# A change to a kernel

A Trainium2 kernel in raw Bass. Each change is traced through the code before it is run; then its result is given, and at the end why.

## The inputs

From the reference program:

~~~python
D_MODEL = 1024
BATCH = 1
SEQ = 1024
DEPTH = 1
CHUNK = 64
N_META = 16
Q_BLOCK = 128
NEG_INF = -1e30
RMS_EPS = 1e-6
ROPE_BASE = 10000.0
MLA_HEADS = 8
MLA_Q_LORA = 256
MLA_KV_LORA = 128
MLA_NOPE = 64
MLA_ROPE = 32
MLA_V = 64
DSA_HEADS = 8
DSA_HEAD_DIM = 64
IDX_HEADS = 8
IDX_DIM = 64
K_SEL_MAX = 256
REL_BUCKETS = 32
REL_MAX_DIST = 128
N_GROUPS = 4
EXPERTS_PER_GROUP = 8
N_EXPERTS = N_GROUPS * EXPERTS_PER_GROUP
TOP_K_EXPERTS = 2
D_EXPERT = 256
MOE_BLOCK = 128
IN_SPLITS = (
    MLA_Q_LORA,
    MLA_KV_LORA,
    MLA_ROPE,
    DSA_HEADS * DSA_HEAD_DIM,
    DSA_HEADS * DSA_HEAD_DIM,
    DSA_HEADS * DSA_HEAD_DIM,
    IDX_HEADS * IDX_DIM,
    IDX_DIM,
    IDX_HEADS,
    D_MODEL,
    D_MODEL,
)
IN_COLS = (MLA_Q_LORA + MLA_KV_LORA + MLA_ROPE + 3 * DSA_HEADS * DSA_HEAD_DIM
           + IDX_HEADS * IDX_DIM + IDX_DIM + IDX_HEADS + 2 * D_MODEL)
kernel_name = "hybrid_mla_dsa_hmoe_chunk_causal"
_drawn_inputs = setup_inputs
def setup_inputs(seed: int = 0) -> dict:
    key = jax.random.key(seed)
    ks = jax.random.split(key, 24)
    f32 = jnp.float32
    nrm = lambda k, shape, fan: jax.random.normal(k, shape, f32) * (fan ** -0.5)
    gain = lambda k, shape: 1.0 + 0.05 * jax.random.normal(k, shape, f32)
    H_A_OUT = MLA_HEADS * MLA_V
    H_B_OUT = DSA_HEADS * DSA_HEAD_DIM
    return {
        "x": jax.random.normal(ks[0], (BATCH, SEQ, D_MODEL), f32),
        "meta_tokens": jax.random.normal(ks[1], (N_META, D_MODEL), f32),
        "norm_mix_g": gain(ks[2], (DEPTH, D_MODEL)),
        "w_in": nrm(ks[3], (DEPTH, D_MODEL, IN_COLS), D_MODEL),
        "mla_cq_norm_g": gain(ks[4], (DEPTH, MLA_Q_LORA)),
        "mla_ckv_norm_g": gain(ks[5], (DEPTH, MLA_KV_LORA)),
        "w_mla_uq": nrm(ks[6], (DEPTH, MLA_Q_LORA, MLA_HEADS * (MLA_NOPE + MLA_ROPE)), MLA_Q_LORA),
        "w_mla_ukv": nrm(ks[7], (DEPTH, MLA_KV_LORA, MLA_HEADS * (MLA_NOPE + MLA_V)), MLA_KV_LORA),
        "w_branch_a": nrm(ks[8], (DEPTH, H_A_OUT, D_MODEL), H_A_OUT),
        "w_branch_b": nrm(ks[9], (DEPTH, H_B_OUT, D_MODEL), H_B_OUT),
        "w_out": nrm(ks[10], (DEPTH, D_MODEL, D_MODEL), D_MODEL),
        "rel_bias": 0.5 * jax.random.normal(ks[11], (REL_BUCKETS, DSA_HEADS), f32),
        "norm_ffn_g": gain(ks[12], (DEPTH, D_MODEL)),
        "w_router_group": nrm(ks[13], (DEPTH, D_MODEL, N_GROUPS), D_MODEL),
        "b_router_group": 0.01 * jax.random.normal(ks[14], (DEPTH, N_GROUPS), f32),
        "w_router_expert": nrm(ks[15], (DEPTH, D_MODEL, N_EXPERTS), D_MODEL),
        "b_router_expert": 0.01 * jax.random.normal(ks[16], (DEPTH, N_EXPERTS), f32),
        "w_exp_gate": nrm(ks[17], (DEPTH, N_EXPERTS, D_MODEL, D_EXPERT), D_MODEL),
        "w_exp_up": nrm(ks[18], (DEPTH, N_EXPERTS, D_MODEL, D_EXPERT), D_MODEL),
        "w_exp_down": nrm(ks[19], (DEPTH, N_EXPERTS, D_EXPERT, D_MODEL), D_EXPERT),
        "norm_final_g": gain(ks[20], (D_MODEL,)),
    }
def setup_inputs(seed=0):
    import zlib
    import numpy as np
    out = dict(_drawn_inputs(seed))
    spreads = {}
    factors = {'mla_cq_norm_g': 3.721,
     'mla_ckv_norm_g': 3.914,
     'b_router_group': 13.826,
     'b_router_expert': 13.754,
     'rel_bias': 3.605}
    for name, (base, spread) in spreads.items():
        noise = np.random.default_rng([zlib.crc32(name.encode()), seed]).standard_normal(out[name].shape)
        drawn = base * np.exp(spread * noise) if base else spread * noise
        out[name] = __import__('jax').numpy.asarray(drawn.astype(out[name].dtype))
    for name, factor in factors.items():
        out[name] = (out[name] * factor).astype(out[name].dtype)
    return out
~~~

## The kernel

This version passes the check below. Parts that the changes do not touch are left out, as marked.

~~~python
from contextlib import ExitStack
import numpy as np
import concourse.bass as bass
from concourse import mybir
ALU = mybir.AluOpType
ACT = mybir.ActivationFunctionType
AX = mybir.AxisListType
F32 = mybir.dt.float32
F32R = mybir.dt.float32r
BF16 = mybir.dt.bfloat16
I32 = mybir.dt.int32
P = 128
D = 1024
T = 1024
META = 16
L = META + T
KT = D // P
NB = T // P
EPS = 1e-6
NEG = -1e30
QL, KVL, ROPE, NOPE, VD = 256, 128, 32, 64, 64
H = 8
HD = 64
QKD = NOPE + ROPE
KSEL = 256
NG, EPG, NE, FE = 4, 8, 32, 256
BUCKETS, MAXD = 32, 128
C_LR, C_QB, C_KB, C_VB, C_QI, C_KI, C_WI, C_GA, C_GB = 0, 416, 928, 1440, 1952, 2464, 2528, 2536, 3560
# ... lines 29 to 35 stand in the diff
K_ID, K_U, K_IOTA, K_DM, K_P, K_D4, K_D8, K_TH = 0, 128, 256, 384, 448, 449, 453, 461
K_COS, K_SIN, K_W = 468, 468 + 9 * 16, 468 + 2 * 9 * 16
def constants():
    c = np.zeros((P, K_W), np.float32)
    c[:, K_ID:K_ID + P] = np.eye(P)
    c[:, K_U:K_U + P] = np.triu(np.ones((P, P)), 1)
    c[:, K_IOTA:K_IOTA + P] = np.arange(P)
    c[:P // 2, K_DM:K_DM + 64] = NEG
# ... lines 44 to 49 left out
    ang = np.arange(L, dtype=np.float32)[:, None] * inv[None, :].astype(np.float32)
    for at, table in ((K_COS, np.cos(ang)), (K_SIN, np.sin(ang))):
# ... lines 52 to 55 left out
    rel = np.arange(REL) - (L - 1)
# ... lines 57 to 64 left out
def hybrid_layer(nc, a, out):
    ctx = ExitStack()
    with ctx:
        base = (nc.sbuf_base if isinstance(nc.sbuf_base, int) else nc.sbuf_base()) + 31 & ~31
        def at(name, shape, dt, off):
            return nc.alloc_sbuf_tensor_at(name, shape, dt, offset=base + off)
        in_use = []
        def sem(name):
            in_use.append(nc.alloc_semaphore(name=name))
            return in_use[-1]
# ... lines 75 to 91 left out
        flat = ps[:, :, :].rearrange("p b n -> p (b n)")
# ... lines 93 to 107 left out
        R_H, R_Q, R_K, R_V = 12288, 12288 + 33280, 12288 + 33280 + 32768, 12288 + 2 * 33280 + 32768
        R_M = R_V + 18432
        R_S = R_M + 9472
        R_W = R_S + 18944
        R_X = R_W + 33280
# ... lines 113 to 146 left out
        Va = at("Va", [P, 9, H * VD], F32, R_V)
        mask = at("mask", [P, OFF[NB]], BF16, R_M)
        score = at("score", [P, OFF[NB]], F32, R_S)
        block = nc.Block
        xb = [at(f"xb{k}", [P, D], F32, R_X + 4096 * k) for k in range(4)]
        sqj = at("sqj", [P, D], F32, R_X + 16384)
        xn = [at(f"xn{k}", [P, D], F32, R_S + 4096 * k) for k in range(2)]
        gmixb = at("gmixb", [P, D], F32, R_S + 8192)
        hot = at("hot", [BUCKETS, REL], F32, R_S + 12288)
        rb32 = at("rb32", [BUCKETS, H], F32, R_S + 16960)
        wiT = at("wiT", [P, L], F32, R_M)
        relf = at("relf", [H, REL], F32, R_M + 4160)
        Qi2 = at("Qi2", [P, H, T], F32R, R_I)
        KiHi = at("KiHi", [P, L], F32R, R_I + 32768)
        KiLo = at("KiLo", [P, L], F32R, R_I + 32768 + 4160)
        rt = [at(f"rt{k}", [P, L], F32, R_X + 4160 * k) for k in range(4)]
        stage = [at(f"stage{k}", [P, 512], F32, R_I + 41088 + 2048 * k) for k in range(4)]
        assert R_I + 41088 + 8192 <= R_M
        kw_raw, kw_rest = (at(nm, [P, KT, 72], dt, R_I + 41088) for nm, dt in (("kw_raw", F32), ("kw_rest", F32R)))
        kw_lead = at("kw_lead", [P, KT, 72], F32R, R_I + 41088 + 2304)
        g_raw, g_rest, g_lead = ([at(f"g_{nm}{k}", [P, KT, 256], dt, R_W + 16384 * k + off) for k in range(2)]
                                 for nm, dt, off in (("raw", F32, 0), ("rest", F32R, 0), ("lead", F32R, 8192)))
        eqm = at("eqm", [P, L], F32, R_I)
        cum = at("cum", [P, L], F32, R_I + 4160)
        one = at("one", [P, L], F32, R_I + 8320)
        lr_raw, lr_rest = (at(nm, [P, KT, LR], dt, R_I + 12480) for nm, dt in (("lr_raw", F32), ("lr_rest", F32R)))
        lr_lead = at("lr_lead", [P, KT, LR], F32R, R_I + 12480 + 13312)
        cqT = at("cqT", [P, 2, T], F32, R_X)
        ckvT = at("ckvT", [P, L], F32, R_X + 8192)
        krT = at("krT", [P, L], F32, R_X + 12352)
        lrn = [at(f"lrn{k}", [P, LR], F32, R_X + 16512 + 1664 * k) for k in range(2)]
        rtmp = at("rtmp", [P, 4, H, 16], F32, R_OT)
        lrj = at("lrj", [P, QL], F32, R_OT + 2048)
# ... lines 180 to 185 stand in the diff
        KH = [at(f"KH{k}", [P, L], F32R, R_H + 16640 + 4160 * k) for k in range(2)]
        KL = [at(f"KL{k}", [P, L], F32R, R_H + 16640 + 8320 + 4160 * k) for k in range(2)]
        DONE_FL = 3 + (NB - 1) * 6 + NB
        candf = cand[:, :].bitcast(F32)
        first = 1
        nsel = NB - first
        rows = [P] * NB + [META]
# ... lines 193 to 196 left out
        scale_a = float((NOPE + ROPE) ** -0.5)
# ... lines 198 to 202 left out
        halves = [(META, META + 512), (META + 512, L)]
        thirds = [(0, 352), (352, 704), (704, L)]
        jobs = ([("gate", p, t, c) for p in range(2, 10) for t in range(2) for c in halves]
                + [("v", p, t, (P * t, min(L, P * (t + 1)))) for p in (10, 11) for t in range(9)]
                + [("q", p, t, c) for p in (12, 13) for t in range(2) for c in halves]
                + [("k", p, t, c) for p in (14, 15) for t in range(2) for c in thirds])
        last_job = {p: n for n, (_, p, _, _) in enumerate(jobs)}
        first_job = {p: n for n, (_, p, _, _) in reversed(list(enumerate(jobs)))}
# ... lines 211 to 219 left out
        item_of = {item: q for q, item in enumerate(items)}
# ... lines 221 to 233 left out
        def copies(u, n):
            return sum(kind == "k" or m % 2 == u for m, (kind, _, _) in enumerate(kv_jobs[:n + 1]))
        (s_con, s_gain, s_gb, s_sq, s_nh, s_var, s_rstd, s_xn, s_tr, s_hh, s_hl, s_cb, s_rel, s_relp, s_relc,
         s_rels, s_reld) = map(sem, ["s_con", "s_gain", "s_gb", "s_sq", "s_nh", "s_var", "s_rstd", "s_xn", "s_tr", "s_hh",
                             "s_hl", "s_cb", "s_rel", "s_relp", "s_relc", "s_rels", "s_reld"])
        s_xs = [sem(f"s_x{k}") for k in range(4)]
        s_gws = [sem(f"s_gw{k}") for k in range(2)]
        s_kww, s_kwh, s_kwl, s_wh, s_wl, s_lrw, s_lrh, s_lrl = map(
            sem, ["s_kww", "s_kwh", "s_kwl", "s_wh", "s_wl", "s_lrw", "s_lrh", "s_lrl"])
# ... lines 243 to 248 stand in the diff
        s_qp, s_qn, s_qc, s_qt, s_qea, s_qed, s_kv, s_kva, s_kvd, s_h0, s_h1 = map(
            sem, ["s_qp", "s_qn", "s_qc", "s_qt", "s_qea", "s_qed", "s_kv", "s_kva", "s_kvd", "s_h0", "s_h1"])
        def count(dve, i, thr, op):
            return dve.tensor_scalar(mask[:, OFF[i]:OFF[i + 1]], score[:, OFF[i]:OFF[i + 1]], thr, 0.0,
                                     op, ALU.add, accum_out=cnt[:, i:i + 1])
        def search(dve, done, k, turns):
            per = nsel + 4
# ... lines 256 to 273 left out
        with block() as blk:
            @blk.sync
            def _(sp):
# ... lines 277 to 306 left out
                for n, (kind, p, t, (lo, hi)) in enumerate(jobs):
# ... lines 308 to 318 left out
                    else:
                        dst, src = vb_d[lo:hi, 256 * (p - 10):256 * (p - 9)], src[0:hi - lo, 0:256]
                    sp.dma_start(dst, src).then_inc(s_gds[n % 4], 16)
                    if n == last_job[p]:
                        if p + 2 < NP:
                            piece_in(p + 2)
                        elif p == NP - 2:
                            sp.dma_start(wuq[:, :, :], a["w_mla_uq"][0].rearrange("(k p) c -> p k c", p=P)
                                         ).then_inc(s_uw, 16)
                            ukv = a["w_mla_ukv"][0].rearrange("c (h n) -> c h n", h=H)
                            for k, w in enumerate((wuk, wuv)):
                                sp.dma_start(w[:, :].rearrange("p (h n) -> p h n", h=H),
                                             ukv[:, :, 64 * k:64 * (k + 1)]).then_inc(s_uw, 16)
                sp.wait_ge(s_reld, 16)
            @blk.tensor
            def _(pe):
                def transposes(b):
                    r = rows[b]
                    pe.wait_ge(s_xn, b + 1)
                    for half in range(2):
                        n = 2 * b + half
                        if n >= 4:
# ... lines 341 to 350 left out
                def idx_job(n, rows_between):
# ... lines 352 to 356 left out
                    if kind == "q":
                        pe.wait_ge(s_wl, p + 1)
                        rows_out, (lo, hi) = P, halves[part]
                        wl, wr_, c = g_lead[p], g_rest[p], slice(P * t, P * (t + 1))
                    else:
                        pe.wait_ge(s_kwl, 1)
                        rows_out, (lo, hi) = 72, thirds[part]
                        wl, wr_, c = kw_lead, kw_rest, slice(0, 72)
# ... lines 365 to 372 left out
                def job(q, n, ks):
                    kind, p, t, (lo, hi) = jobs[n]
                    bank = item_bank(q)
# ... lines 376 to 394 left out
                def latents(q, b):
                    r, own = rows[b], slice(cols[b], cols[b] + rows[b])
# ... lines 397 to 402 left out
                def latent_rows(q, b):
                    r, bank = rows[b], item_bank(q)
# ... lines 405 to 408 left out
                    pe.transpose(ps[0:96, bank, 384:384 + r], krx[b % 2][0:r, :], ident[0:r, 0:r]).then_inc(s_gj, 1)
# ... lines 410 to 425 left out
                for n, (i, h) in enumerate(steps):
# ... lines 427 to 429 left out
                    for part, keys in enumerate((KiHi, KiLo)):
                        for lo, hi in chunks(WID[i])[1]:
                            mm = pe.matmul(flat[:, o + lo:o + hi], Qi2[:, h, P * i:P * (i + 1)],
# ... lines 433 to 438 left out
                for q in range(EARLY, NI):
                    kind, n = items[q]
                    if kind == "job":
                        job(q, n, range(KT))
                    elif kind == "lr":
                        latents(q, n)
                    else:
# ... lines 446 to 451 stand in the diff
                    for h in range(H):
                        mm = pe.transpose(ps[0:QKD, 2 * (b % 2) + h // 4, P * (h % 4):P * (h % 4 + 1)],
# ... lines 454 to 472 stand in the diff
                        pe.wait_ge(s_kvd, copies(1, n - 4))
# ... lines 474 to 485 stand in the diff
                src = ps[0:QKD, 2 * (b % 2) + 1, :].rearrange("p (h n) -> p h n", h=4)
                dve.tensor_scalar(QTa[0:QKD, 4:8, P * b:P * (b + 1)], src, scale_a, None,
                                  ALU.mult).then_inc(s_qed, 1)
            def kv_copy(copy, u, n, done):
                kind, i, part = kv_jobs[n]
                bank = ps[:, 4 + n % 4, :]
                if kind == "k":
                    lo, hi = THIRD[part]
                    copy(KTa[0:NOPE, i + u, lo:hi], bank[NOPE * u:NOPE * (u + 1), 0:hi - lo]).then_inc(done, 1)
                elif n % 2 == u:
                    r = min(P, L - P * i)
                    copy(Va[0:r, i, :], bank[0:r, :]).then_inc(done, 1)
            @blk.scalar
            def _(act):
                def lead(p):
# ... lines 501 to 503 left out
                    act.copy(g_lead[p % 2][:, :, :], g_raw[p % 2][:, :, :]).then_inc(s_wh, 1)
                def rows_lead(b):
                    r = rows[b]
                    for half in range(2):
# ... lines 508 to 510 left out
                        act.copy(hHi[:, 4 * half:4 * half + 4, cols[b]:cols[b] + r], src).then_inc(s_hh, 1)
                def idx_out(n):
                    kind, p, t, part = idx_jobs[n]
                    act.wait_ge(s_ij, n + 1)
                    bank = ps[:, 4 + n % 4, :]
                    if kind == "q":
                        for u in range(2):
                            act.copy(Qi2[64 * u:64 * (u + 1), 4 * p + 2 * t + u, 512 * part:512 * (part + 1)],
                                     bank[64 * u:64 * (u + 1), :]).then_inc(s_ie, 1)
                    else:
                        lo, hi = thirds[part]
                        act.copy(wiT[64:72, lo:hi], bank[64:72, 0:hi - lo]).then_inc(s_wp, 1)
                        for u in range(2):
                            act.copy(KiHi[64 * u:64 * (u + 1), lo:hi], bank[0:64, 0:hi - lo]).then_inc(s_ie, 1)
                def job_out(q, n):
# ... lines 526 to 534 left out
                    elif kind == "k":
                        act.copy(dst, src).then_inc(s_ge, 1)
                    else:
                        act.copy(stage[n % 4][0:hi - lo, 0:256], ps[0:hi - lo, item_bank(q), 0:256]).then_inc(s_ge, 1)
                    if n == first_job[p] + 1 and 3 <= p < NP - 1:
                        lead(p + 1)
                def latents_out(q, b):
                    r = rows[b]
                    bank = ps[0:r, item_bank(q), :]
# ... lines 544 to 546 left out
                    act.copy(lrn[b % 2][0:r, :], bank[:, 0:LR]).then_inc(s_lsq, 1)
# ... lines 548 to 552 left out
                    else:
                        act.copy(ss[0:r, 2 * b:2 * b + 1], con[0:r, 0:1]).then_inc(s_lsq, 1)
# ... lines 555 to 559 left out
                def latent_rows_out(q, b):
                    r, bank = rows[b], ps[:, item_bank(q), :]
                    act.wait_ge(s_gj, q + 1)
                    if b < NB:
                        for k in range(2):
                            act.activation(cqT[:, k, P * b:P * (b + 1)], bank[:, P * k:P * (k + 1)], ACT.Copy,
                                           scale=gcq[:, k:k + 1]).then_inc(s_lc, 1)
                    act.activation(ckvT[:, cols[b]:cols[b] + r], bank[:, 256:256 + r], ACT.Copy,
                                   scale=gckv[:, 0:1]).then_inc(s_lc, 1)
                    act.copy(krT[NOPE:QKD, cols[b]:cols[b] + r], bank[NOPE:QKD, 384:384 + r]).then_inc(s_ge, 1)
                for b in range(9):
# ... lines 571 to 575 left out
                    if b == 0:
                        act.wait_ge(s_relp, 3)
                        act.copy(relf[:, :], flat[0:H, 4 * 512:4 * 512 + REL]).then_inc(s_relc, 1)
# ... lines 579 to 584 left out
                    if b == 6:
                        lead(1)
                rows_lead(8)
                act.wait_ge(s_kww, 16)
                act.copy(kw_lead[:, :, :], kw_raw[:, :, :]).then_inc(s_kwh, 1)
                for n in range(len(idx_jobs)):
                    idx_out(n)
                lead(2)
                act.wait_ge(s_rels, 16)
                act.dma_start(rel_d, rel_s.unsqueeze(1).to_broadcast([H, P, REL])).then_inc(s_reld, 16)
                for n, (i, h) in enumerate(steps):
# ... lines 596 to 599 left out
                    act.activation(rt[n % 4][:, 0:WID[i]], flat[:, o:o + WID[i]], ACT.Relu).then_inc(s_re, 1)
                    if n == 12:
                        lead(3)
# ... lines 603 to 606 left out
                for q in range(EARLY, NI):
                    kind, n = items[q]
                    if kind == "job":
                        job_out(q, n)
                        if n == EARLY + 1:
                            act.wait_ge(s_lrw, 16)
                            act.copy(lr_lead[:, :, :], lr_raw[:, :, :]).then_inc(s_lrh, 1)
                    elif kind == "lr":
                        latents_out(q, n)
# ... lines 616 to 627 stand in the diff
                for n in range(len(kv_jobs)):
                    act.wait_ge(s_kv, n + 1)
                    kv_copy(act.copy, 0, n, s_kva)
                    if n == 2:
                        act.wait_ge(s_qea, NB)
                        act.copy(q_lead[0][0:QKD, :], QTa[0:QKD, 0, :]).then_inc(s_h0, 1)
                    if n == 4:
                        act.wait_ge(s_kva, 3)
                        act.copy(KH[0][0:NOPE, :], KTa[0:NOPE, 0, :]).then_inc(s_h0, 1)
            @blk.gpsimd
            def _(pool):
                def rest(p):
                    pool.wait_ge(s_wh, p + 1)
                    pool.tensor_tensor(g_rest[p % 2][:, :, :], g_raw[p % 2][:, :, :],
                                       g_lead[p % 2][:, :, :].bitcast(F32), ALU.subtract).then_inc(s_wl, 1)
                chain = [0]
                def link(ins):
                    chain[0] += 1
                    ins.then_inc(s_lsc, 1)
                def linked():
                    pool.wait_ge(s_lsc, chain[0])
                def latents_norm(b):
                    r, x = rows[b], lrn[b % 2]
                    pool.wait_ge(s_lsq, 3 * (b + 1))
                    for k, n in enumerate((QL, KVL)):
# ... lines 653 to 678 left out
                for k in range(2):
                    link(pool.memset(krx[k][:, 0:NOPE], 0.0))
# ... lines 681 to 690 left out
                pool.tensor_tensor(kw_rest[:, :, :], kw_raw[:, :, :], kw_lead[:, :, :].bitcast(F32),
                                   ALU.subtract).then_inc(s_kwl, 1)
                rest(4)
                pool.wait_ge(s_lrh, 1)
                pool.tensor_tensor(lr_rest[:, :, :], lr_raw[:, :, :], lr_lead[:, :, :].bitcast(F32),
                                   ALU.subtract).then_inc(s_lrl, 1)
                at_job = {b: jobs[LATE + b][1] for b in range(9)}
                p = 5
                for b in range(9):
                    while p < NP and p <= at_job[b] + 1:
                        rest(p)
                        p += 1
                    latents_norm(b)
# ... lines 704 to 709 stand in the diff
                    r = rows[b]
                    for half in range(2):
                        n = 2 * b + half
                        dve.wait_ge(s_hh, n + 1)
                        src = ps[:, n % 4, :].rearrange("p (k n) -> p k n", k=4)[:, :, 0:r]
                        own = (slice(4 * half, 4 * half + 4), slice(cols[b], cols[b] + r))
                        dve.tensor_tensor(hLo[:, own[0], own[1]], src, hHi[:, own[0], own[1]].bitcast(F32),
                                          ALU.subtract).then_inc(s_hl, 1)
                def rest(p):
                    dve.wait_ge(s_wh, p + 1)
                    dve.tensor_tensor(g_rest[p % 2][:, :, :], g_raw[p % 2][:, :, :],
                                      g_lead[p % 2][:, :, :].bitcast(F32), ALU.subtract).then_inc(s_wl, 1)
# ... lines 722 to 741 left out
                for n, (kind, p, t, part) in enumerate(idx_jobs):
                    bank = ps[:, 4 + n % 4, :]
                    dve.wait_ge(s_ie, 2 * (n + 1))
                    if kind == "q":
                        for u in range(2):
                            c, j = slice(512 * part, 512 * (part + 1)), 4 * p + 2 * t + u
                            lead = Qi2[64 * u:64 * (u + 1), j, c].bitcast(F32)
                            dve.tensor_tensor(Qi2[64 * (1 - u):64 * (2 - u), j, c],
                                              bank[64 * u:64 * (u + 1), :], lead, ALU.subtract).then_inc(s_il, 1)
                    else:
                        lo, hi = thirds[part]
                        for u in range(2):
                            dve.tensor_tensor(KiLo[64 * u:64 * (u + 1), lo:hi], bank[0:64, 0:hi - lo],
                                              KiHi[0:64, lo:hi].bitcast(F32), ALU.subtract).then_inc(s_il, 1)
# ... lines 756 to 791 left out
                dve.memset(one[:, :], 1.0).then_inc(s_fl, 1)
                dve.memset(mask[:, 0:OFF[first]], 0.0).then_inc(s_fl, 1)
                for i in range(first, NB):
                    count(dve, i, candf[:, i:i + 1], ALU.is_gt).then_inc(s_fl, 1)
                k = 2 + nsel
                dve.wait_ge(s_fl, k)
                dve.tensor_scalar(need[:, first:NB], cnt[:, first:NB], -1.0, float(KSEL), ALU.mult,
                                  ALU.add).then_inc(s_fl, 1)
                k += 1
                dve.wait_ge(s_fl, k)
                for i in range(first, NB):
                    s, w, thr = score[:, OFF[i]:OFF[i + 1]], WID[i], candf[:, i:i + 1]
                    dve.tensor_scalar(eqm[:, 0:w], s, thr, None, ALU.is_equal).then_inc(s_fl, 1)
                    dve.wait_ge(s_fl, k + 1)
                    dve.tensor_tensor_scan(cum[:, 0:w], one[:, 0:w], eqm[:, 0:w], 0.0, ALU.mult,
                                           ALU.add).then_inc(s_fl, 1)
                    dve.wait_ge(s_fl, k + 2)
                    dve.scalar_tensor_tensor(eqm[:, 0:w], cum[:, 0:w], need[:, i:i + 1], eqm[:, 0:w],
                                             ALU.is_le, ALU.mult).then_inc(s_fl, 1)
                    dve.wait_ge(s_fl, k + 3)
                    dve.scalar_tensor_tensor(cum[:, 0:w], s, thr, eqm[:, 0:w], ALU.is_gt,
                                             ALU.add).then_inc(s_fl, 1)
                    dve.wait_ge(s_fl, k + 4)
                    dve.tensor_scalar(mask[:, OFF[i]:OFF[i + 1]], cum[:, 0:w], -1.0, -NEG, ALU.add,
                                      ALU.mult).then_inc(s_fl, 1)
                    k += 5
                dve.wait_ge(s_fl, k)
                for i in range(NB):
                    dve.memset(mask[0:64, OFF[i + 1] - 64:OFF[i + 1]], NEG).then_inc(s_fl, 1)
                assert k + NB == DONE_FL
                chain = [0]
                def link(ins):
                    chain[0] += 1
                    ins.then_inc(s_qc, 1)
                def linked():
                    dve.wait_ge(s_qc, chain[0])
                def rotate(x1, x2, o1, o2, c, s, t):
                    link(dve.tensor_tensor(t[0], x1, c, ALU.mult))
                    link(dve.tensor_tensor(t[1], x2, s, ALU.mult))
                    link(dve.tensor_tensor(t[2], x1, s, ALU.mult))
                    link(dve.tensor_tensor(t[3], x2, c, ALU.mult))
                    linked()
# ... lines 834 to 850 stand in the diff
                    rotate(q[:, :, 64:80], q[:, :, 80:96], qtok[b % 2][:, :, 64:80],
                           qtok[b % 2][:, :, 80:96], c, s, t)
                    linked()
# ... lines 854 to 859 stand in the diff
                for n in range(len(kv_jobs)):
                    dve.wait_ge(s_kv, n + 1)
                    kv_copy(dve.tensor_copy, 1, n, s_kvd)
                    if n == 4:
                        dve.wait_ge(s_h0, 3)
                        dve.tensor_tensor(q_rest[0][0:QKD, :], QTa[0:QKD, 0, :], q_lead[0][0:QKD, :].bitcast(F32),
                                          ALU.subtract).then_inc(s_h1, 1)
                    if n == 7:
                        dve.wait_ge(s_h0, 4)
                        dve.tensor_tensor(KL[0][0:NOPE, :], KTa[0:NOPE, 0, :], KH[0][0:NOPE, :].bitcast(F32),
                                          ALU.subtract).then_inc(s_h1, 1)
        VS = [at(f"VS{k}", [P, 9, 2 * VD], F32R, R_W + 16384 + 7168 + 4608 * k) for k in range(2)]
        px_lo = [at(f"px{i}", [P, P * (i + 2)], F32, R_W + 16384 + 512 * ((0, 2, 5, 9)[i])) for i in range(4)]
        px_hi = [[at(f"px{nm}{i}", [P, P * (i + 2)], F32, home + 512 * (0, 6, 13, 21)[i - 4]) for i in range(4, NB)]
                 for nm, home in (("a", R_S), ("b", R_H))]
        RING = 4
        pH = [at(f"pH{k}", [P, 512], F32R, R_X + 4096 * k) for k in range(RING)]
        pL = [at(f"pL{k}", [P, 512], F32R, R_X + 4096 * k + 2048) for k in range(RING)]
        oT = [at(f"oT{k}", [P, 512], F32, R_X + 4096 * RING + 2048 * k) for k in range(2)]
        otmp = [at(f"otmp{k}", [P, 4, VD], F32, R_S + 16384 + 1024 * k) for k in range(2)]
        OaT = at("OaT", [P, 4, T], F32, R_W)
        ObT = at("ObT", [P, 4, T], F32, R_S)
        KR = [at(f"KR{k}", [P, L], F32, R_K + 4160 * k) for k in range(2)]
        QR = [at(f"QR{k}", [P, T], F32, R_K + 8320 + 4096 * k) for k in range(2)]
        QS = [at(f"QS{k}", [P, T], F32R, R_Q + 4096 * k) for k in range(2)]
        sbias = [at(f"sbias{k}", [P, L], F32, R_V + 4160 * k) for k in range(2)]
        tb = [at(f"tb{k}", [P, L], F32, (R_Q + 8192, R_V + 8320)[k]) for k in range(2)]
        VR = [at(f"VR{k}", [P, 9, HD], F32, (R_Q + 12352, R_V + 12480)[k]) for k in range(2)]
        wbr = [at(f"wbr{k}", [P, 2, 4, 256], F32, R_K + 16640 + 8192 * k) for k in range(2)]
        def load_branch_weights(sp, piece, done):
            for br, name in enumerate(("w_branch_a", "w_branch_b")):
                sp.dma_start(wbr[piece % 2][:, br, :, :], a[name][0].rearrange("(k p) c -> p k c", p=P)
                             [:, :, 256 * piece:256 * (piece + 1)]).then_inc(done, 16)
        s_qr, s_kr, s_vd, s_tb = ([sem(f"s_{nm}{k}") for k in range(2)] for nm in ("qr", "kr", "vd", "tb"))
        s_wb = sem("s_wb")
# ... lines 895 to 937 left out
        for k in range(len(turns)):
            shut = any(w - 1 <= k <= w + 2 for w in WIDE)
            bank = min((n for n in last_on if not (n == 2 and shut)), key=last_on.get)
# ... lines 941 to 951 left out
        (s_qk, s_mx, s_ml, s_ex, s_t, s_ld, s_rs, s_pv, s_ot, s_qa, s_rc, s_om, s_oe, s_z, s_vz, s_hl, s_hr, s_vl,
         s_vr) = map(sem, ["s_qk", "s_mx", "s_ml", "s_ex", "s_t", "s_ld", "s_rs", "s_pv", "s_ot", "s_qa", "s_rc",
                           "s_om", "s_oe", "s_z", "s_vz", "s_hs", "s_hr", "s_vl", "s_vr"])
        with block() as blk:
            @blk.sync
            def _(sp):
                for h in range(H):
# ... lines 959 to 978 left out
                    sp.dma_start(VR[k][0:META, 8, :], vb_d[T:L, c]).then_inc(s_vd[k], 16)
# ... lines 980 to 984 left out
            def _(pe):
                def qk(g):
                    s, i = g // 4, block_of(g)
                    hh = s // 2
                    if g % 8 == 0:
                        if hh == 0:
                            pe.wait_ge(s_h1, 4)
# ... lines 992 to 1000 left out
                    o, w, own = scores(g), WID[i], slice(P * i, P * (i + 1))
                    _, parts = chunks(w)
# ... lines 1003 to 1030 left out
                def turn(k):
# ... lines 1032 to 1047 left out
                    bank = bank_of(k)
# ... lines 1049 to 1080 left out
            def _(act):
# ... lines 1082 to 1094 left out
                for k in range(len(turns)):
                    kind, s, t = turns[k]
                    if kind == "p":
# ... lines 1098 to 1101 left out
                        act.copy(pH[n % RING][:, lo:512], bank_of(k)[:, lo:512]).then_inc(s_ld, 1)
                    for before in pv_after[k]:
# ... lines 1104 to 1109 left out
                        act.copy(oT[done % 2][:, :], ps[:, 7, :]).then_inc(s_ot, 1)
                    if kind == "o":
                        act.wait_ge(s_t, k + 1)
                        to, j = (ObT, s // 4 - 4) if sparse(s) else (OaT, s // 4)
                        act.copy(to[:, j, 512 * (s % 2):512 * (s % 2 + 1)], bank_of(k)).then_inc(s_oe, 1)
# ... lines 1115 to 1117 left out
            def _(dve):
# ... lines 1119 to 1150 left out
                for k in range(len(turns)):
# ... lines 1152 to 1154 left out
                    if kind == "p":
# ... lines 1156 to 1163 left out
                        dve.tensor_tensor(pL[n % RING][:, lo:512], bank_of(k)[:, lo:512],
                                          pH[n % RING][:, lo:512].bitcast(F32), ALU.subtract).then_inc(s_rs, 1)
# ... lines 1166 to 1174 left out
            def _(pool):
# ... lines 1176 to 1186 left out
                def values(hh):
                    if hh >= 2:
                        pool.wait_ge(s_pv, p_no[last_tile(2 * (hh - 2) + 1)] + 1)
                    if hh < H:
                        raw = Va[:, :, VD * hh:VD * (hh + 1)]
                    else:
                        pool.wait_ge(s_vd[hh % 2], 32 * ((hh - H) // 2 + 1))
                        raw = VR[hh % 2][:, :, :]
                    to = VS[hh % 2]
                    pool.tensor_copy(to[:, 0:8, 0:VD], raw[:, 0:8, :]).then_inc(s_vl, 1)
                    pool.tensor_copy(to[0:META, 8, 0:VD], raw[0:META, 8, :]).then_inc(s_vl, 1)
                    pool.wait_ge(s_vl, 2 * (hh + 1))
                    pool.tensor_tensor(to[:, 0:8, VD:2 * VD], raw[:, 0:8, :], to[:, 0:8, 0:VD].bitcast(F32),
                                       ALU.subtract).then_inc(s_vr, 1)
                    pool.tensor_tensor(to[0:META, 8, VD:2 * VD], raw[0:META, 8, :], to[0:META, 8, 0:VD].bitcast(F32),
                                       ALU.subtract).then_inc(s_vr, 1)
                def queries(hh):
                    k = hh % 2
                    if hh < H:
                        pool.tensor_copy(q_lead[k][0:QKD, :], QTa[0:QKD, hh, :]).then_inc(s_hl, 1)
                        pool.wait_ge(s_hl, 2 * hh - 1)
                        pool.tensor_tensor(q_rest[k][0:QKD, :], QTa[0:QKD, hh, :], q_lead[k][0:QKD, :].bitcast(F32),
                                           ALU.subtract).then_inc(s_hr, 1)
                    else:
# ... lines 1211 to 1213 left out
                        pool.tensor_tensor(QS[k][64:128, :], QR[k][64:128, :], QS[k][64:128, :].bitcast(F32),
                                           ALU.subtract).then_inc(s_hr, 1)
                        pool.wait_ge(s_hr, 2 * hh - 1)
                def keys(hh):
                    k = hh % 2
                    if hh < H:
                        rows_k, raw = NOPE, KTa[0:NOPE, hh, :]
                    else:
                        pool.wait_ge(s_kr[k], 32 * ((hh - H) // 2 + 1))
                        rows_k, raw = P, KR[k][:, :]
                    pool.tensor_copy(KH[k][0:rows_k, :], raw).then_inc(s_hl, 1)
                    pool.wait_ge(s_hl, 2 * hh)
                    pool.tensor_tensor(KL[k][0:rows_k, :], raw, KH[k][0:rows_k, :].bitcast(F32),
                                       ALU.subtract).then_inc(s_hr, 1)
# ... lines 1228 to 1254 left out
        s_ow, s_ol = sem("s_ow"), sem("s_ol")
        def wo_leading(act, n):
            half, lo, hi = wo_part[n]
            act.copy(wo_lead[n][:, :, :], wo[half][:, :, lo:hi]).then_inc(s_ow, 1)
        def wo_remainder(dve, n):
            half, lo, hi = wo_part[n]
            dve.wait_ge(s_ow, n + 1)
            dve.tensor_tensor(wo_rest[half][:, :, lo:hi], wo[half][:, :, lo:hi],
                              wo_lead[n][:, :, :].bitcast(F32), ALU.subtract).then_inc(s_ol, 1)
# ... lines 1264 to 1279 left out
        s_yh, s_yl = sem("s_yh"), sem("s_yl")
        x2 = [at(f"x2{k}", [P, D], F32, R_W + 4096 * k) for k in range(2)]
        x2T = [at(f"x2T{k}", [P, KT, P], F32, R_W + 8192 + 4096 * k) for k in range(2)]
        s_wo, s_gt, s_bp, s_y1, s_y2, s_y3, s_bw, s_bh, s_bl, s_oh, s_ol2 = map(
            sem, ["s_wo", "s_gt", "s_bp", "s_y1", "s_y2", "s_y3", "s_bw", "s_bh", "s_bl", "s_oh", "s_ol2"])
        s_gts = [s_gt, sem("s_gt1")]
        s_gf, s_wr, s_xr, s_op, s_h1, s_s2, s_v2, s_r2, s_x2, s_xo, s_t2, s_t2a, s_t2d, s_rp, s_rl, s_rb = map(
            sem, ["s_gf", "s_wr", "s_xr", "s_op", "s_h1", "s_s2", "s_v2", "s_r2", "s_x2", "s_xo", "s_t2",
                  "s_t2a", "s_t2d", "s_rp", "s_rl", "s_rb"])
        s_wg = sem("s_wg")
        s_xrs, s_xos = [s_xr, sem("s_xr1")], [s_xo, sem("s_xo1")]
        JOBS = 16
        with block() as blk:
            @blk.sync
            def _(sp):
# ... lines 1295 to 1320 left out
                for b in range(NB + 1):
                    if b < NB:
                        if b >= 2:
                            sp.wait_ge(s_h1, b - 1)
# ... lines 1325 to 1329 left out
            def _(pe):
# ... lines 1331 to 1347 left out
                def router(b):
                    pe.wait_ge(s_h1, b + 1)
# ... lines 1350 to 1368 left out
                for b in range(NB):
                    if b < 2:
                        pe.wait_ge(s_y2, JOBS - 3 + b)
                    else:
                        pe.wait_ge(s_h1, b - 1)
# ... lines 1374 to 1394 left out
            def _(act):
# ... lines 1396 to 1402 left out
                def rows_lead(br, part, k):
                    c = slice(512 * part, 512 * (part + 1))
                    act.copy(o_lead[br][:, k:k + 2, c], (OaT, ObT)[br][:, k:k + 2, c]).then_inc(s_oh, 1)
                def turn(b):
# ... lines 1407 to 1409 left out
                    act.copy(x2T[b % 2][:, 0:4, :], ps[:, 4, :].rearrange("p (k n) -> p k n", k=4)).then_inc(s_t2a, 1)
                def leading(b):
# ... lines 1412 to 1414 left out
                    act.copy(y_lead[b % 2][:, :, :], yT[:, :, P * b:P * (b + 1)]).then_inc(s_yh, 1)
# ... lines 1416 to 1431 left out
                for b in range(NB):
                    if b + 2 < NB:
                        leading(b + 2)
                    act.wait_ge(s_h1, b + 1)
# ... lines 1436 to 1440 left out
            def _(dve):
                def weights_rest(m):
                    dve.wait_ge(s_bh, m + 1)
                    c = slice(P * (m % 2), P * (m % 2 + 1))
                    dve.tensor_tensor(wb_rest[m // 2 % 2][:, :, :, c], wbr[m // 2 % 2][:, :, :, c],
                                      wb_lead[m % 2][:, :, :, :].bitcast(F32), ALU.subtract).then_inc(s_bl, 1)
                def rows_rest(n):
# ... lines 1448 to 1450 left out
                    dve.tensor_tensor(o_rest[br][:, k:k + 2, c], (OaT, ObT)[br][:, k:k + 2, c],
                                      o_lead[br][:, k:k + 2, c].bitcast(F32), ALU.subtract).then_inc(s_ol2, 1)
# ... lines 1453 to 1479 left out
                def remainder(b):
# ... lines 1481 to 1483 left out
                    dve.tensor_tensor(y_rest[b % 2][:, :, :], yT[:, :, P * b:P * (b + 1)],
                                      y_lead[b % 2][:, :, :].bitcast(F32), ALU.subtract).then_inc(s_yl, 1)
# ... lines 1486 to 1505 left out
                for b in range(NB):
                    dve.wait_ge(s_op, b + 1)
                    dve.wait_ge(s_xrs[b % 2], 16 * (b // 2 + 1))
                    dve.tensor_tensor(h1[:, b, :], flat[:, 1024 * (b % 2):1024 * (b % 2 + 1)], xr[b % 2][:, :],
                                      ALU.add).then_inc(s_h1, 1)
                    dve.wait_ge(s_h1, b + 1)
# ... lines 1512 to 1535 left out
        wts = expert_weights(a, at, sem, R_K)
        tabs = moe_tables(nc, a, at, sem, block, ps, con, rl, upperb, onesb, R_H, R_K, wts, xn2_d, s_xos)
        experts(nc, a, at, sem, block, ps, flat, con, h1, nhalf, tabs, xn2_d, ys_d, out, R_H, R_K, ss, var, rstd,
                wts)
U = 4
def expert_weights(a, at, sem, R_K):
    return dict(
# ... lines 1543 to 1547 left out
        WG=[sem(f"m_wg{u}") for u in range(U)],
        WD=[sem(f"m_wd{u}") for u in range(U)],
# ... lines 1550 to 1557 left out
def moe_tables(nc, a, at, sem, block, ps, con, rl, upperb, onesb, R_H, R_K, wts, xn2_d, s_xos):
# ... lines 1559 to 1604 left out
    tokf, hi, emp, tok2 = (t(SMALL, f"r_tok{k}", NBLK) for k in range(4))
# ... lines 1606 to 1613 left out
    s_rt, s_rx, s_rk, s_ab, s_sl, s_tt, s_xz, s_ov = map(
        sem, ["s_rt", "s_rx", "s_rk", "s_ab", "s_sl", "s_tt", "s_xz", "s_ov"])
    wts["G"] = [sem(f"m_g{u}") for u in range(U)]
    wts["m_wl"] = sem("m_wl")
# ... lines 1618 to 1639 left out
    def gathers(pool):
# ... lines 1641 to 1646 left out
        for u in range(U):
            pool.indirect_dma_start(out=xs[u][:, :], out_offset=None, in_=xn2_d,
                                    in_offset=bass.IndirectOffsetOnAxis(ap=tok_i[:, u:u + 1], axis=0),
                                    bounds_check=T - 1, oob_is_err=False).then_inc(wts["G"][u], 16)
# ... lines 1651 to 1679 left out
    def link(ins):
        chain[0] += 1
        ins.then_inc(s_rt, 1)
# ... lines 1683 to 1710 left out
    def choose(dve):
# ... lines 1712 to 1739 left out
        dve.tensor_tensor(e4[:, :, :], g, bc(gm[:, :].unsqueeze(2), NB, 4), ALU.subtract).then_inc(s_rx, 1)
        dve.tensor_tensor(dif[:, :], top[:, 1, :], top[:, 0, :], ALU.subtract).then_inc(s_rx, 1)
# ... lines 1742 to 1842 left out
def experts(nc, a, at, sem, block, ps, flat, con, h1, nhalf, tabs, xn2_d, ys_d, out, R_H, R_K, ss, var, rstd,
# ... lines 1844 to 1861 left out
    S = {n: sem(n) for n in names}
    S["m_wl"], G = wts["m_wl"], wts["G"]
    ST = [S["m_st"], sem("m_st1")]
    extra = overflow(sem, ps, ident, xs, ye, xsT, sg, hm, hmT, tk, dk, wk, wts, tok_i, dst_i, slot_w, ov_e, xn2_d,
                     ys_d, tabs["s_tt"], tabs["s_ov"], ST)
    last = final(a, at, sem, ps, flat, ident, h1, nhalf, ys_d, out, R_K, ss, var, rstd, S["m_tx"], extra["o_fin"])
    with block() as blk:
# ... lines 1869 to 1889 left out
        def _(pool):
            tabs["gathers"](pool)
            def gather(n, r, u):
# ... lines 1893 to 1897 left out
                pool.indirect_dma_start(out=xs[u][:, :], out_offset=None, in_=xn2_d,
                                        in_offset=bass.IndirectOffsetOnAxis(ap=tk[u][:, 0:1], axis=0),
                                        bounds_check=T - 1, oob_is_err=False).then_inc(G[u], 16)
            def scatter(n, half, u, first):
# ... lines 1902 to 1908 left out
                pool.indirect_dma_start(out=ys_d, out_offset=bass.IndirectOffsetOnAxis(ap=dk[u % 2][:, 0:1], axis=0),
                                        in_=ye[u % 2][:, :], in_offset=None,
                                        bounds_check=2 * T - 1, oob_is_err=False).then_inc(ST[u % 2], 16)
# ... lines 1912 to 1988 left out
        def _(act):
            def lead(n, turn_n, u, part):
# ... lines 1991 to 1993 left out
                act.copy(w_lead[part][:, :, :, :], wgu[u][:, :, 2 * part:2 * part + 2, :]).then_inc(S["m_wl"], 1)
# ... lines 1995 to 2039 left out
        def _(dve):
            def rest(n, u, part):
                dve.wait_ge(S["m_wl"], n * 4 + (part + 1))
                dve.tensor_tensor(w_rest[u][:, :, 2 * part:2 * part + 2, :], wgu[u][:, :, 2 * part:2 * part + 2, :],
                                  w_lead[part][:, :, :, :].bitcast(F32), ALU.subtract).then_inc(S["m_wr"], 1)
            def front(n, u):
                for half in range(2):
                    dve.wait_ge(S["m_xa"], n * 2 + (half + 1))
                    c = slice(4 * half, 4 * half + 4)
                    dve.tensor_tensor(x_rest[u % 2][:, c, :], ps[:, half, :].rearrange("p (k n) -> p k n", k=4),
                                      x_lead[u % 2][:, c, :].bitcast(F32), ALU.subtract).then_inc(S["m_xd"], 1)
# ... lines 2051 to 2299 left out
~~~

## The check

Each version is built for the chip and then run in the instruction-level simulator with its race detector on. The run must end, and the outputs must be finite and agree with the reference within bounds. A version can fail by a data race, a semaphore race, a deadlock, NaN or inf, wrong values, a read of memory that it has not written, or a refusal by the build. The simulator fills memory that was never written with NaN and refuses most reads of bytes that still belong to an earlier tile. The race detector takes semaphore waits and drains, with what follows from them, as order. Queue order serves between TensorE's matmuls and transposes, except in the row-tile case below; on another engine it does not order a compute instruction's write after an earlier compute instruction's read, whatever the distance. It also counts as data races, when nothing orders them, two engines on one PSUM bank and 32-partition quadrant, reads included; two matmuls from different row tiles of one tiling mode into one bank and quadrant; and two Pool instructions in which different Q7 cores both read or both write the same 16 partitions, the cores being counted from each operand's start partition. A wait on an engine's compute instruction covers its earlier compute instructions. Most reads of SBUF or PSUM bytes last written under another tensor's name are refused, padding included.

## Change 1, to the kernel above

~~~diff
--- before.py
+++ after.py
@@ -29,7 +29,7 @@
 LR = QL + KVL + ROPE
 WID = [META + P * (i + 1) for i in range(NB)]
 OFF = [sum(WID[:i]) for i in range(NB + 1)]
-THIRD = [(0, 347), (347, 694), (694, L)]
+THIRD = [(0, 352), (352, 704), (704, L)]
 REL = L + P
 OVF = 15
 NBLK = NE + OVF + 1
@@ -180,6 +180,14 @@
         krx = [at(f"krx{k}", [P, 96], F32, R_OT + 3072 + 384 * k) for k in range(2)]
         wuq = at("wuq", [P, 2, H * QKD], F32, R_W)
         wuk, wuv = (at(nm, [P, H * 64], F32, R_W + 6144 + off) for nm, off in (("wuk", 0), ("wuv", 2048)))
+        wuq_rest = at("wuq_rest", [P, 2, H * QKD], F32R, R_W)
+        wukv, wukv_rest = (at(nm, [P, H * 128], dt, R_W + 6144) for nm, dt in (("wukv", F32), ("wukv_rest", F32R)))
+        cq_rest = at("cq_rest", [P, 2, T], F32R, R_X)
+        ckv_rest = at("ckv_rest", [P, L], F32R, R_X + 8192)
+        cq_lead = at("cq_lead", [P, 2, T], F32R, R_V)
+        ckv_lead = at("ckv_lead", [P, L], F32R, R_S)
+        wuq_lead = at("wuq_lead", [P, 2, H * QKD], F32R, R_S + 4160)
+        wukv_lead = at("wukv_lead", [P, H * 128], F32R, R_S + 4160 + 6144)
         qtok = [at(f"qtok{k}", [P, H, QKD], F32, R_W + 10240 + 3072 * k) for k in range(2)]
         q_lead = [at(f"q_lead{k}", [P, T], F32R, R_H + 4096 * k) for k in range(2)]
         q_rest = [at(f"q_rest{k}", [P, T], F32R, R_H + 8192 + 4096 * k) for k in range(2)]
@@ -243,6 +251,7 @@
         s_ij, s_ie, s_il, s_wp, s_wi, s_lg, s_re, s_sc = map(
             sem, ["s_ij", "s_ie", "s_il", "s_wp", "s_wi", "s_lg", "s_re", "s_sc"])
         s_gj, s_ge, s_tk, s_fl, s_uw = map(sem, ["s_gj", "s_ge", "s_tk", "s_fl", "s_uw"])
+        s_us, s_ur, s_qh = sem("s_us"), sem("s_ur"), sem("s_qh")
         s_gds = [sem(f"s_gd{k}") for k in range(4)]
         s_lsq, s_lv, s_lrs, s_lsc, s_lc, s_ln, s_kz = map(
             sem, ["s_lsq", "s_lv", "s_lrs", "s_lsc", "s_lc", "s_ln", "s_kz"])
@@ -446,6 +455,7 @@
                         latent_rows(q, n)
                 def q_transposes(b):
                     pe.wait_ge(s_qn, b + 1)
+                    pe.wait_ge(s_qh, b + 1)
                     if b >= 2:
                         pe.wait_ge(s_qea, b - 1)
                         pe.wait_ge(s_qed, b - 1)
@@ -454,19 +464,23 @@
                                           qtok[b % 2][:, h, :], ident)
                     mm.then_inc(s_qt, 1)
                 pe.wait_ge(s_ge, NI)
-                pe.wait_ge(s_uw, 48)
+                pe.wait_ge(s_ur, 3)
                 for b in range(NB):
                     if b >= 2:
                         pe.wait_ge(s_qn, b - 1)
-                    o = (4 + 2 * (b % 2)) * 512
-                    for c, n in ((0, 512), (512, 256)):
-                        for k in range(2):
-                            mm = pe.matmul(flat[:, o + c:o + c + n], cqT[:, k, P * b:P * (b + 1)],
-                                           wuq[:, k, c:c + n], start=(k == 0), stop=(k == 1))
+                        pe.wait_ge(s_qh, b - 1)
+                    o, own = (4 + 2 * (b % 2)) * 512, slice(P * b, P * (b + 1))
+                    for k in range(2):
+                        for x, y in ((cq_lead, wuq_lead), (cq_lead, wuq_rest), (cq_rest, wuq_lead)):
+                            for c, n in ((0, 512), (512, 256)):
+                                mm = pe.matmul(flat[:, o + c:o + c + n], x[:, k, own], y[:, k, c:c + n],
+                                               start=(k == 0 and x is cq_lead and y is wuq_lead),
+                                               stop=(k == 1 and x is cq_rest))
                     mm.then_inc(s_qp, 1)
                     if b >= 1:
                         q_transposes(b - 1)
                 q_transposes(NB - 1)
+                pe.wait_ge(s_ur, 4)
                 for n, (kind, i, part) in enumerate(kv_jobs):
                     if n >= 4:
                         pe.wait_ge(s_kva, copies(0, n - 4))
@@ -474,12 +488,16 @@
                     bank = ps[:, 4 + n % 4, :]
                     if kind == "k":
                         lo, hi = THIRD[part]
-                        mm = pe.matmul(bank[:, 0:hi - lo], wuk[:, 64 * i:64 * (i + 2)], ckvT[:, lo:hi],
-                                       start=True, stop=True)
+                        c = slice(64 * i, 64 * (i + 2))
+                        pe.matmul(bank[:, 0:hi - lo], wukv_lead[:, c], ckv_lead[:, lo:hi], start=True, stop=False)
+                        pe.matmul(bank[:, 0:hi - lo], wukv_lead[:, c], ckv_rest[:, lo:hi], start=False, stop=False)
+                        mm = pe.matmul(bank[:, 0:hi - lo], wukv_rest[:, c], ckv_lead[:, lo:hi], start=False, stop=True)
                     else:
                         r = min(P, L - P * i)
-                        mm = pe.matmul(bank[0:r, :], ckvT[:, P * i:P * i + r], wuv[:, :],
-                                       start=True, stop=True)
+                        own = slice(P * i, P * i + r)
+                        pe.matmul(bank[0:r, :], ckv_lead[:, own], wukv_lead[:, 512:1024], start=True, stop=False)
+                        pe.matmul(bank[0:r, :], ckv_lead[:, own], wukv_rest[:, 512:1024], start=False, stop=False)
+                        mm = pe.matmul(bank[0:r, :], ckv_rest[:, own], wukv_lead[:, 512:1024], start=False, stop=True)
                     mm.then_inc(s_kv, 1)
             def q_out(dve, b):
                 dve.wait_ge(s_qt, b + 1)
@@ -616,12 +634,22 @@
                     else:
                         latent_rows_out(q, n)
                 act.wait_ge(s_ge, NI)
-                for k in range(2):
-                    act.copy(KH[k][NOPE:QKD, :], krT[NOPE:QKD, :]).then_inc(s_h0, 1)
-                for b in range(NB):
+                def query_out(b):
                     act.wait_ge(s_qt, b + 1)
                     src = ps[0:QKD, 2 * (b % 2), :].rearrange("p (h n) -> p h n", h=4)
                     act.mul(QTa[0:QKD, 0:4, P * b:P * (b + 1)], src, scale_a).then_inc(s_qea, 1)
+                for b in range(NB):
+                    act.wait_ge(s_qp, b + 1)
+                    if b >= 2:
+                        act.wait_ge(s_qt, b - 1)
+                    o = (4 + 2 * (b % 2)) * 512
+                    q = flat[:, o:o + H * QKD].rearrange("p (h c) -> p h c", h=H)
+                    act.copy(qtok[b % 2][:, :, 0:NOPE], q[:, :, 0:NOPE]).then_inc(s_qh, 1)
+                    if b in (2, 4):
+                        act.copy(KH[b // 2 - 1][NOPE:QKD, :], krT[NOPE:QKD, :]).then_inc(s_h0, 1)
+                    if b >= 1:
+                        query_out(b - 1)
+                query_out(NB - 1)
                 act.wait_ge(s_fl, DONE_FL)
                 for k in range(4):
                     act.wait_ge(s_gds[k], 16 * len(range(k, len(jobs), 4)))
@@ -704,6 +732,17 @@
                 while p < NP:
                     rest(p)
                     p += 1
+                def parts(n, lead, rest_of, raw):
+                    pool.tensor_copy(lead, raw).then_inc(s_us, 1)
+                    pool.wait_ge(s_us, n + 1)
+                    pool.tensor_tensor(rest_of, raw, lead.bitcast(F32), ALU.subtract).then_inc(s_ur, 1)
+                pool.wait_ge(s_lc, 2 * NB + 9)
+                parts(0, cq_lead[:, :, :], cq_rest[:, :, :], cqT[:, :, :])
+                pool.wait_ge(s_fl, DONE_FL)
+                parts(1, ckv_lead[:, :], ckv_rest[:, :], ckvT[:, :])
+                pool.wait_ge(s_uw, 48)
+                parts(2, wuq_lead[:, :, :], wuq_rest[:, :, :], wuq[:, :, :])
+                parts(3, wukv_lead[:, :], wukv_rest[:, :], wukv[:, :])
             @blk.vector
             def _(dve):
                 def rows_rest(b):
@@ -834,17 +873,12 @@
                     link(dve.tensor_tensor(o1, t[0], t[1], ALU.subtract))
                     link(dve.tensor_tensor(o2, t[2], t[3], ALU.add))
                 dve.wait_ge(s_ln, 9)
-                dve.wait_ge(s_h0, 2)
-                for k in range(2):
-                    dve.tensor_tensor(KL[k][NOPE:QKD, :], krT[NOPE:QKD, :], KH[k][NOPE:QKD, :].bitcast(F32),
-                                      ALU.subtract).then_inc(s_h1, 1)
                 for b in range(NB):
                     dve.wait_ge(s_qp, b + 1)
                     if b >= 2:
                         dve.wait_ge(s_qt, b - 1)
                     o = (4 + 2 * (b % 2)) * 512
                     q = flat[:, o:o + H * QKD].rearrange("p (h c) -> p h c", h=H)
-                    link(dve.tensor_copy(qtok[b % 2][:, :, 0:NOPE], q[:, :, 0:NOPE]))
                     c = cosv[:, b, :].unsqueeze(1).to_broadcast([P, H, 16])
                     s = sinv[:, b, :].unsqueeze(1).to_broadcast([P, H, 16])
                     t = [rtmp[:, k, :, :] for k in range(4)]
@@ -854,6 +888,11 @@
                     dve.sem_inc(s_qn, 1)
                     if b >= 1:
                         q_out(dve, b - 1)
+                    if b in (4, 6):
+                        k = b // 2 - 2
+                        dve.wait_ge(s_h0, k + 1)
+                        dve.tensor_tensor(KL[k][NOPE:QKD, :], krT[NOPE:QKD, :], KH[k][NOPE:QKD, :].bitcast(F32),
+                                          ALU.subtract).then_inc(s_h1, 1)
                 q_out(dve, NB - 1)
                 for k in range(4):
                     dve.wait_ge(s_gds[k], 16 * len(range(k, len(jobs), 4)))
~~~

### Trace

1. The diff in order.
- `THIRD` becomes (0,352),(352,704),(704,1040).
- New names: `wuq_rest` over `wuq` (R_W), `wukv` and `wukv_rest` over `wuk`/`wuv` (R_W+6144), `cq_rest` and `ckv_rest` over `cqT`/`ckvT`, `cq_lead` at R_V, `ckv_lead`, `wuq_lead` and `wukv_lead` at R_S.
- New semaphores `s_us`, `s_ur`, `s_qh`.
- PE: `q_transposes` waits on `s_qh`. The q matmuls wait for `s_ur` 3, use three products and wait on `s_qh` for bank reuse. The kv matmuls wait for `s_ur` 4 and use three products.
- ACT: copies the nope columns of q from PSUM to `qtok`. The `KH` rope copies move to b = 2 and 4.
- Pool: four `parts` calls at its tail.
- DVE: loses the nope copy. The `KL` rope subtractions move to b = 4 and 6, with their `s_h0` wait.

2. `THIRD`: the widths are 352, 352 and 336, and 352*4 = 1408 bytes fits a 2 KiB bank. All are even and cover 1040. This closes.

3. Does Pool's first wait resolve? `pool.wait_ge(s_lc, 2 * NB + 9)` asks for 25. `latent_rows_out` increments twice for each of b = 0..7 (16) and once for each of nine blocks, so 25 exactly. The last increment covers the earlier ACT copies. `parts(0)` copies `cqT` to `cq_lead` (`s_us` 1), waits for 1, then writes `cq_rest` in place over `cqT`. That is an exact elementwise overlap, and `cqT` is read under the name ACT wrote. The whole of `cq_lead` and `cq_rest` is written before PE reads them.

4. May `cq_lead` disturb something at R_V? R_I is not printed as a number. If R_I is the largest value its assert allows, R_V - 30848, then `lr_lead` runs to R_V + 8256 and overlaps it. The last `lr_lead` readers are the latent matmuls. `latent_rows(8)` follows them on PE, and ACT's 25th `s_lc` increment follows `s_gj`, so those readers are done. The remaining layout is left out.

5. `parts(1)` waits `s_fl` for DONE_FL, after all reads of `score`, so R_S may be overwritten: 4160 + 6144 + 4096 = 14400 of 18944 bytes. `ckvT` was written by ACT under `ckvT` and is read under it. This closes by `pool.wait_ge(s_fl, DONE_FL)`.

6. `parts(2)` waits `s_uw` for 48, which is three DMAs of 16 each. `wuq` was loaded by `sp.dma_start(wuq[:, :, :], ...)` and is read as `wuq`; `wuq_rest` is then written over it. PE reads `wuq_lead` and `wuq_rest` after `s_ur` 3. Names agree.

7. `parts(3, wukv_lead[:, :], wukv_rest[:, :], wukv[:, :])`: who writes `wukv`? The tensor covers R_W+6144 to R_W+10240. The load is outside the diff and still reads `for k, w in enumerate((wuk, wuv)): sp.dma_start(w[:, :]...)`. So bytes 6144 to 8191 were last written under `wuk` and 8192 to 10239 under `wuv`. No printed line writes `wukv`, and the diff adds none in the unprinted parts. `tensor_copy(lead, raw)` therefore reads 4096 bytes per partition whose last writer has another name. The values would be right (the nope columns in 0:512, the value columns in 512:1024), but the check refuses such a read. Is this perhaps a view like `candf = cand[:, :].bitcast(F32)`? No: `wukv` comes from `at(...)`, which calls `alloc_sbuf_tensor_at` with a name of its own. The refusal does not depend on the schedule.

8. The q split at b = 0. ACT waits `s_qp` 1 and runs `act.copy(qtok[0][:, :, 0:NOPE], q[:, :, 0:NOPE])`. DVE waits for the same `s_qp` 1 and runs `rotate(q[:, :, 64:80], ...)`. Here o = 2048, so q covers columns 2048 to 2815, bank 4 and half of bank 5, on all 128 partitions. Heads 0 to 4 have nope columns in bank 4 (h = 4 spans 384 to 447), and their rope columns are there too. Does a wait separate the engines? ACT's waits are `s_qp` and `s_qt`; DVE's are `s_qp`, `s_qt` and its own `s_qc` chain, and at b = 4 and 6, after the rotation, `s_h0`. Neither waits for the other before reading. The columns are disjoint, but the Trainium skill's PSUM page states that ScalarE and VectorE reads of one bank and quadrant collide even at disjoint columns. This is a second fault: a PSUM bank race, on every b. The former DVE nope copy avoided it by keeping one reader engine.

9. Which of the two comes first? On Pool, the third `s_ur` increment belongs to the subtraction of `parts(2)`, and the next instruction is the `wukv` copy with no wait in front of it. On PE, `s_ur` 3 only releases the first q matmul; 2*3*2 = 12 matmuls must finish before `s_qp` reaches 1, and only then do ACT and DVE read bank 4. The `wukv` read therefore starts first.

10. Deadlock around q: at b = 2 PE waits `s_qn` and `s_qh` 1, given in iteration 0 by DVE and ACT. After q matmul 2, `q_transposes(1)` waits `s_qn`/`s_qh` 2, from iteration 1, which need `s_qp` 2 only. `q_transposes(2)`, after matmul 3, needs `s_qea` and `s_qed` 1, from `query_out(0)` and `q_out(0)` in iteration 1. ACT iteration 7 ends with `query_out(6)` and then `query_out(7)`. The counts advance; no cycle.

11. Accumulation: only k = 0, lead times lead, has `start=True` for each of the two column ranges. These sit in separate banks (4 and 5 for even b, 6 and 7 for odd b), as (0,512) fills the first and (512,256) starts the second, so neither start clears the other's bits. `stop` for k = 1 with `cq_rest` is last. The kv products start and stop once each in their own bank. This holds.

12. The rope keys: ACT's b = 2 and 4 copies give `s_h0` 1 and 2. DVE waits 1 at b = 4 and 2 at b = 6. The later `s_h0` values 3 and 4 and the four `s_h1` increments are unchanged. ACT's read of `krT` follows `act.wait_ge(s_ge, NI)`, and DVE inherits that order through `s_h0`. No fault here.

13. Weighing: there are two faults, both certain on every schedule. The `wukv` read under a name that nothing wrote comes ahead of the ACT and DVE meeting in bank 4. The forecast is a refused read; if the naming were not held against it, the bank race would follow.

Verdict before the run: it reads memory that it has not written, or goes out of bounds (chance of passing: 4 in 100).

### Result

The version read memory that it had not written, or went out of bounds.

~~~text
RuntimeError: Attempt to read data for sbuf tensor wukv_133 (id: 90) accessed memory that's potentially conflicting with
  - wuk_130 (line 70, 
~~~

## Trying a fix

Step 7 found it: `wukv_133` (id 90) is the raw operand of `parts(3, ...)`, and `wuk` is the loaded name; line 70 is the allocation in `at`, and there the message is cut. The load must write `wukv`. Step 8's bank race needs DVE behind `s_qh`.

~~~diff
--- before.py
+++ after.py
@@ -336,6 +336,6 @@
                                          ).then_inc(s_uw, 16)
                             ukv = a["w_mla_ukv"][0].rearrange("c (h n) -> c h n", h=H)
-                            for k, w in enumerate((wuk, wuv)):
-                                sp.dma_start(w[:, :].rearrange("p (h n) -> p h n", h=H),
+                            for k in range(2):
+                                sp.dma_start(wukv[:, 512 * k:512 * (k + 1)].rearrange("p (h n) -> p h n", h=H),
                                              ukv[:, :, 64 * k:64 * (k + 1)]).then_inc(s_uw, 16)
                 sp.wait_ge(s_reld, 16)
@@ -876,4 +876,5 @@
                 for b in range(NB):
                     dve.wait_ge(s_qp, b + 1)
+                    dve.wait_ge(s_qh, b + 1)
                     if b >= 2:
                         dve.wait_ge(s_qt, b - 1)
~~~

Both DMAs now write halves of `wukv`, so the Pool copy reads the name last written, and `s_uw` still reaches 48. DVE reads each q bank pair after ACT's copy; ACT's copy b needs only `s_qp` b + 1 and `s_qt` b - 1, so no cycle arises. PE reuses the banks after `s_qn` and `s_qh`. The remaining risk is a fault in left-out layout or in a stage that the refused read hid. Chance of passing: 83 in 100.

The patched version passed the check.

The patched version passed in the simulator and was not run on a chip. The run confirms the renamed load. It does not test the `s_qh` wait alone, so that hunk is not proven necessary by a run. The renamed load puts the same bytes at the same addresses, so that hunk only meets the check's rule on names. The `s_qh` wait changes the order: it puts DVE's reads of the q banks after ACT's. The price is the overlap of ACT's nope copy with DVE's rotation of the same block. `dve.wait_ge(s_qp, b + 1)` is now implied, and `wuk, wuv` are unused in the printed lines.

## Why change 1 failed

The stated check decides the first fault: most reads of bytes last written under another tensor's name are refused, this one included. Before the change the kv matmuls read `wuk` and `wuv`, the names that the DMAs wrote.

The stated check also counts as a data race two engines on one PSUM bank and quadrant with no order between them, reads included. Before the change DVE alone read the q banks between PE's writes.

A chip would not be harmed by the `wukv` read. Both names give the same addresses and the same column order, and the wait for 48 covers all three DMAs, whose full increments the Trainium skill's DMA page treats as data landed. Only the checker objects.

The trace in hindsight. The forecast was right. Step 7 decided it, and step 9 correctly put this read ahead of the q matmuls' results. Step 4 rested on an assumed R_I and on left-out layout. The second fault of step 8 is ordered away in the patched version: DVE waits on `s_qh` before it reads the q banks. The failing run stopped before that race could show, so whether the race would be reported is not run; on a chip the PSUM page says such reads collide when they meet.

To carry over. When a change reads an existing region through a new allocation, check that the writes of those bytes were renamed too. When work on one PSUM bank and quadrant is split between ScalarE and VectorE, check for a wait that orders their accesses, reads included.
